# A change to a kernel

A Trainium2 kernel in Tile. Each change is traced through the code before it is run; then its result is given, and at the end why.

## The inputs

From the reference program:

~~~python
D_MODEL = 1024
BATCH = 1
SEQ = 2048
DEPTH = 1
EPS = 1e-6
CONV_WIDTH = 4
MIX_WIDTH = 2 * D_MODEL
ATT_HEAD_DIM = 64
ATT_WIDTH = MIX_WIDTH // 4
ATT_HEADS = ATT_WIDTH // ATT_HEAD_DIM
Q_BLOCK = 128
SSD_HEAD_DIM = 64
SSD_WIDTH = MIX_WIDTH // 2
SSD_HEADS = SSD_WIDTH // SSD_HEAD_DIM
SSD_GROUPS = 2
SSD_STATE = 128
SSD_CHUNK = 128
SSD_CONV_DIM = SSD_WIDTH + 2 * SSD_GROUPS * SSD_STATE
DT_MIN = 0.001
DT_MAX = 0.1
LRU_WIDTH = MIX_WIDTH // 4
LRU_BLOCKS = 8
LRU_BLOCK_DIM = LRU_WIDTH // LRU_BLOCKS
LRU_C = 8.0
IN_SIZES = (ATT_WIDTH, ATT_WIDTH, ATT_WIDTH, ATT_WIDTH, ATT_HEADS,
            SSD_WIDTH, SSD_CONV_DIM, SSD_HEADS,
            LRU_WIDTH, LRU_WIDTH)
D_IN = sum(IN_SIZES)
kernel_name = 'hymba_fox_ssd_rglru_hybrid'
_drawn_inputs = setup_inputs
def setup_inputs(seed: int = 0) -> dict:
    key = jax.random.key(seed)
    ks = jax.random.split(key, 24)
    f32 = jnp.float32
    L = DEPTH
    nrm = lambda k, s: jax.random.normal(k, s, f32)
    x = nrm(ks[0], (BATCH, SEQ, D_MODEL))
    norm_g = 1.0 + 0.05 * nrm(ks[1], (L, D_MODEL))
    w_in = nrm(ks[2], (L, D_MODEL, D_IN)) * D_MODEL ** -0.5
    q_norm_g = 1.0 + 0.05 * nrm(ks[3], (L, ATT_HEAD_DIM))
    k_norm_g = 1.0 + 0.05 * nrm(ks[4], (L, ATT_HEAD_DIM))
    forget_b = jax.random.uniform(ks[5], (L, ATT_HEADS), f32, minval=1.0, maxval=4.0)
    ssd_conv_w = nrm(ks[6], (L, CONV_WIDTH, SSD_CONV_DIM)) * CONV_WIDTH ** -0.5
    ssd_conv_b = 0.02 * nrm(ks[7], (L, SSD_CONV_DIM))
    dt0 = jnp.exp(jax.random.uniform(ks[8], (L, SSD_HEADS), f32) * (math.log(DT_MAX) - math.log(DT_MIN)) + math.log(DT_MIN))
    ssd_dt_bias = dt0 + jnp.log(-jnp.expm1(-dt0))
    ssd_a_log = jnp.log(jax.random.uniform(ks[9], (L, SSD_HEADS), f32, minval=1.0, maxval=16.0))
    ssd_d = 1.0 + 0.1 * nrm(ks[10], (L, SSD_HEADS))
    ssd_norm_g = 1.0 + 0.05 * nrm(ks[11], (L, SSD_WIDTH))
    lru_conv_w = nrm(ks[12], (L, CONV_WIDTH, LRU_WIDTH)) * CONV_WIDTH ** -0.5
    lru_conv_b = 0.02 * nrm(ks[13], (L, LRU_WIDTH))
    lru_w_a = nrm(ks[14], (L, LRU_BLOCKS, LRU_BLOCK_DIM, LRU_BLOCK_DIM)) * LRU_BLOCK_DIM ** -0.5
    lru_b_a = 0.02 * nrm(ks[15], (L, LRU_WIDTH))
    lru_w_x = nrm(ks[16], (L, LRU_BLOCKS, LRU_BLOCK_DIM, LRU_BLOCK_DIM)) * LRU_BLOCK_DIM ** -0.5
    lru_b_x = 0.02 * nrm(ks[17], (L, LRU_WIDTH))
    a_pow_c = jax.random.uniform(ks[18], (L, LRU_WIDTH), f32, minval=0.9, maxval=0.999)
    s = a_pow_c ** (1.0 / LRU_C)
    lru_lambda = jnp.log(s) - jnp.log1p(-s)
    w_out = nrm(ks[19], (L, MIX_WIDTH, D_MODEL)) * MIX_WIDTH ** -0.5
    return {'x': x, 'norm_g': norm_g, 'w_in': w_in, 'q_norm_g': q_norm_g, 'k_norm_g': k_norm_g,
            'forget_b': forget_b, 'ssd_conv_w': ssd_conv_w, 'ssd_conv_b': ssd_conv_b,
            'ssd_dt_bias': ssd_dt_bias, 'ssd_a_log': ssd_a_log, 'ssd_d': ssd_d,
            'ssd_norm_g': ssd_norm_g, 'lru_conv_w': lru_conv_w, 'lru_conv_b': lru_conv_b,
            'lru_w_a': lru_w_a, 'lru_b_a': lru_b_a, 'lru_w_x': lru_w_x, 'lru_b_x': lru_b_x,
            'lru_lambda': lru_lambda, 'w_out': w_out}
def setup_inputs(seed=0):
    import zlib
    import numpy as np
    out = dict(_drawn_inputs(seed))
    spreads = {}
    factors = {'q_norm_g': 8.0, 'k_norm_g': 8.0, 'ssd_conv_b': 3.497, 'lru_b_a': 64.0, 'lru_b_x': 52.417}
    for name, (base, spread) in spreads.items():
        noise = np.random.default_rng([zlib.crc32(name.encode()), seed]).standard_normal(out[name].shape)
        drawn = base * np.exp(spread * noise) if base else spread * noise
        out[name] = jnp.asarray(drawn.astype(out[name].dtype))
    for name, factor in factors.items():
        out[name] = (out[name] * factor).astype(out[name].dtype)
    return out
~~~

## The kernel

This version passes the check below. Parts that the changes do not touch are left out, as marked.

~~~python
from contextlib import ExitStack
import concourse.bass as bass
import concourse.tile as tile
from concourse import mybir
from concourse.masks import make_identity
from concourse._compat import with_exitstack
F32 = mybir.dt.float32
F32R = mybir.dt.float32r
I32 = mybir.dt.int32
BF16 = mybir.dt.bfloat16
AF = mybir.ActivationFunctionType
ALU = mybir.AluOpType
AX = mybir.AxisListType
PSUM = bass.MemoryType.PSUM
DRAM = bass.MemoryType.DRAM
P = 128
S = 2048
D = 1024
NT = S // P
KD = D // P
EPS = 1e-6
C_Q, C_K, C_V, C_ZA, C_F, C_ZS, C_X, C_DT, C_XL, C_ZL = (
    0, 512, 1024, 1536, 2048, 2056, 3080, 4616, 4632, 5144)
NEG = -1.0e30
NSL = 8
NQ = 4
QB = 5
FIRST = 12
RATE = 260
LEAD = 3
ZPOOL = True
LORD = "x0 x1 z0 g0 x2 z1 g1 x3 z2 z3 g2 g3"
# ... lines 33 to 38 stand in the diff
XB = 7
PB = (2, 3, 2, 1)
@with_exitstack
def hybrid_block(ctx, tc, x, norm_g, w_in, q_norm_g, k_norm_g, forget_b, ssd_conv_w, ssd_conv_b,
                 ssd_dt_bias, ssd_a_log, ssd_d, ssd_norm_g, lru_conv_w, lru_conv_b, lru_w_a,
                 lru_b_a, lru_w_x, lru_b_x, lru_lambda, w_out, out):
    nc = tc.nc
    def tpool(**kw):
        if kw.get("space") is not DRAM:
            kw["reuse_waits"] = "tile"
        return tc.tile_pool(**kw)
    V, A, G, T = nc.vector, nc.scalar, nc.gpsimd, nc.tensor
    dma = nc.sync.dma_start
    w_in = w_in[0]
    w_out = w_out[0]
# ... lines 54 to 76 stand in the diff
    ident = ctile("ident", [P, P])
    make_identity(nc, ident)
    ones = ctile("ones", [P, P])
    V.memset(ones, 1.0)
    tri = ctile("tri", [P, P])
    G.affine_select(out=tri, in_=ones, pattern=[[1, P]], compare_op=ALU.is_ge, fill=0.0,
                    base=0, channel_multiplier=-1)
    drow = ctile("drow", [P, 16])
    G.dma_start(drow, ssd_d[0:1, :].partition_broadcast(P))
# ... lines 86 to 91 left out
    dt = ctile("dt", [P, NT, 16])
    etot = ctile("etot", [P, NT, 16])
    rsn = ctile("rsn", [P, NT, 2])
    lsp = ctile("lsp", [P, 4])
    nlsp = ctile("nlsp", [P, 4])
    def rsqrt(pool, y, v, n, tag):
        i1 = pool.tile([P, n], I32, name=f"{tag}_i", tag="rs_i")
        t = pool.tile([P, n], F32, name=f"{tag}_t", tag="rs_t")
        V.tensor_scalar(i1, v.bitcast(I32), 1, None, op0=ALU.logical_shift_right)
        V.tensor_scalar(y.bitcast(I32), i1, -1.0, float(0x5F3759DF), op0=ALU.mult, op1=ALU.add)
        for _ in range(3):
            V.tensor_tensor(t, y, v, op=ALU.mult)
            V.scalar_tensor_tensor(t, t, -0.5, y, op0=ALU.mult, op1=ALU.mult)
            V.scalar_tensor_tensor(y, t, 1.5, y, op0=ALU.add, op1=ALU.mult)
# ... lines 106 to 108 left out
        A.activation(t, v, AF.Sqrt, scale=scale, bias=eps)
        V.tensor_scalar(h, v, 0.5 * scale, 0.5 * EPS, op0=ALU.mult, op1=ALU.add)
        V.reciprocal(y, t)
        V.scalar_tensor_tensor(t, y, h, y, op0=ALU.mult, op1=ALU.mult)
# ... lines 113 to 118 left out
        A.activation(e, ax, AF.Tanh, scale=1.0 / 16.0)
        V.tensor_scalar(d, e, 1.0, None, op0=ALU.add)
        V.reciprocal(d, d)
        V.tensor_scalar(e, e, -1.0, 1.0, op0=ALU.mult, op1=ALU.add)
        V.tensor_tensor(e, e, d, op=ALU.mult)
        for _ in range(3):
            V.tensor_tensor(e, e, e, op=ALU.mult)
        V.tensor_scalar(d, e, 2.0, None, op0=ALU.add)
        V.reciprocal(d, d)
        V.tensor_tensor(e, e, d, op=ALU.mult)
        V.tensor_tensor(z2, e, e, op=ALU.mult)
# ... lines 130 to 132 left out
        V.scalar_tensor_tensor(p, p, 1.0, e, op0=ALU.add, op1=ALU.mult)
        V.tensor_scalar(ax, xin, 0.0, None, op0=ALU.max)
        V.scalar_tensor_tensor(y, p, 2.0, ax, op0=ALU.mult, op1=ALU.add)
# ... lines 136 to 143 left out
    uh, ul = [], []
    for tb in range(4):
        up = upa if tb < 2 else upb
        uh.append([up.tile([P, 512], F32R, name=f"uh{tb}_{k}", tag=f"uh{tb}_{k}")
                   for k in range(KD)])
        ul.append([up.tile([P, 512], F32R, name=f"ul{tb}_{k}", tag=f"ul{tb}_{k}")
                   for k in range(KD)])
    gcount = [0]
    def weights(cols, rawp=wrp, eng=(V,)):
        n = sum(w for _, w in cols)
        i = gcount[0]
        gcount[0] += 1
        wh, wl = [], []
        for k in range(KD):
            raw = rawp.tile([P, n], F32, name=f"wr{i}_{k}", tag="wr")
            h = wp.tile([P, n], F32R, name=f"wh{i}_{k}", tag="wh")
            l = wp.tile([P, n], F32R, name=f"wl{i}_{k}", tag="wl")
            o = 0
            for c, w in cols:
                dma(raw[:, o:o + w], w_in[k * P:(k + 1) * P, c:c + w])
                o += w
            A.copy(h, raw)
            eng[k % len(eng)].tensor_tensor(l, raw, h.bitcast(F32), op=ALU.subtract)
            wh.append(h)
            wl.append(l)
        return wh, wl, n
# ... lines 170 to 176 left out
    with tpool(name="p0", bufs=2) as p0, tpool(name="p01", bufs=1) as p01, \
# ... lines 178 to 208 left out
        for nm, src in (("qg", q_norm_g), ("kg", k_norm_g)):
# ... lines 210 to 220 left out
        A.activation(p01.tile([P, 1], F32, name="tab"), eps, AF.Sqrt)
# ... lines 222 to 227 left out
                    sq = cv3.tile([P, D], BF16, name=f"sq{t}", tag="acc")
# ... lines 229 to 248 left out
        for tb in range(AHEAD):
            norm_x(tb)
        for tb in range(4):
            if tb + AHEAD < 4:
                norm_x(tb + AHEAD)
            for k in range(KD):
                pt, tag = ((psY, "Y"), (pst, "pt"))[(tb * KD + k) % 5 % 2]
                pt = pt.tile([P, 512], F32, name=f"pu{tb}_{k}", tag=tag)
# ... lines 257 to 278 left out
    def proj_tok(w, t, name):
        wh, wl, n = w
        ps = psj.tile([P, 512], F32, name=name, tag="pj")
        h, l, sl = uh[t // 4], ul[t // 4], slice(t % 4 * P, t % 4 * P + P)
        for k in range(KD):
            T.matmul(ps[:, 0:n], h[k][:, sl], wh[k], start=(k == 0), stop=False)
            T.matmul(ps[:, 0:n], h[k][:, sl], wl[k], start=False, stop=False)
            T.matmul(ps[:, 0:n], l[k][:, sl], wh[k], start=False, stop=(k == KD - 1))
        return ps
    def proj_tok2(w, t2, name, space=None):
        wh, wl, n = w
        pp, tag = space or (psj, "pj")
        ps = pp.tile([P, 2, 256], F32, name=name, tag=tag)
        for k in range(KD):
            for i in range(2):
                t = t2 * 2 + i
                h, l, sl = uh[t // 4], ul[t // 4], slice(t % 4 * P, t % 4 * P + P)
                last = k == KD - 1
                T.matmul(ps[:, i, :], h[k][:, sl], wh[k], start=(k == 0 and i == 0), stop=False,
                         skip_group_check=True)
                T.matmul(ps[:, i, :], h[k][:, sl], wl[k], start=False, stop=False,
                         skip_group_check=True)
                ins = T.matmul(ps[:, i, :], l[k][:, sl], wh[k], start=False, stop=last,
                               skip_group_check=True)
        anchor[0] = ins
        return ps
    anchor = [None, None]
    def proj_ch(w, m, tb, name):
        wh, wl, n = w
        ps = psj.tile([P, 512], F32, name=name, tag="pj")
        ms = slice(m * P, m * P + P)
# ... lines 310 to 352 stand in the diff
        if prev is None:
            G.memset(rt[:, 0:3], 0.0)
        else:
            G.tensor_copy(rt[:, 0:3], prev[:, 512:515])
        A.activation(acc, rt[:, 3:515], AF.Identity, scale=c1(wname, 3 * ntile + m),
                     bias=c1(bname, m))
        for k in range(3):
            V.scalar_tensor_tensor(acc, rt[:, k:k + 512], c1(wname, k * ntile + m), acc,
                                   op0=ALU.mult, op1=ALU.add)
        return rt
    def gates(g1):
        dtb = g1.tile([P, 16], F32, name="dtb")
        alg = g1.tile([P, 16], F32, name="alg")
        fgb = g1.tile([P, 8], F32, name="fgb")
        G.dma_start(dtb, ssd_dt_bias[0:1, :].partition_broadcast(P))
        G.dma_start(alg, ssd_a_log[0:1, :].partition_broadcast(P))
        G.dma_start(fgb, forget_b[0:1, :].partition_broadcast(P))
        xd = g1.tile([P, NT, 16], F32, name="xd")
        V.tensor_tensor(xd, dt, dtb.unsqueeze(1).broadcast_to([P, NT, 16]),
                        op=ALU.add)
        fx = g1.tile([P, NT, 8], F32, name="fx")
        V.tensor_tensor(fx, etot[:, :, 0:8], fgb.unsqueeze(1).broadcast_to([P, NT, 8]),
                        op=ALU.add)
        softplus(g1, dt.rearrange("p a b -> p (a b)"), xd.rearrange("p a b -> p (a b)"),
                 [P, 256], "spd")
        A.activation(alg, alg, AF.Exp)
        V.tensor_scalar(alg, alg, -1.0, None, op0=ALU.mult)
        adt2 = g1.tile([P, 256], F32, name="adt")
        adt = adt2.rearrange("p (a b) -> p a b", b=16)
        V.tensor_tensor(adt, dt, alg.unsqueeze(1).broadcast_to([P, NT, 16]), op=ALU.mult)
# ... lines 383 to 391 left out
        A.activation(etot.rearrange("p a b -> p (a b)"), pa[:, 0:256], AF.Exp)
        V.tensor_tensor(dec.rearrange("p a b -> p (a b)"), pa[:, 0:256], acs2,
                        op=ALU.subtract)
        A.activation(dec, dec, AF.Exp)
        V.tensor_tensor(dec, dec, dt, op=ALU.mult)
        ar = g1.tile([P, 2, P], F32, name="ar")
        for h in range(2):
            pq = psY.tile([P, 512], F32, name=f"par{h}", tag="Y")
            T.transpose(pq[:, 0:P], acs2[:, h * P:(h + 1) * P], ident)
            V.tensor_copy(ar[:, h, :], pq[:, 0:P])
        dma(acs_d.rearrange("(h c) e l -> (c e) h l", h=2), ar)
        fx2 = fx.rearrange("p a b -> p (a b)")
        V.tensor_scalar(fx2, fx2, -1.0, None, op0=ALU.mult)
        lf = g1.tile([P, P], F32, name="lf")
        softplus(g1, lf, fx2, [P, P], "spf")
        V.tensor_scalar(lf, lf, -1.0, None, op0=ALU.mult)
        pc = psY.tile([P, 512], F32, name="pc", tag="Y")
        T.matmul(pc[:, 0:P], tri, lf, start=True, stop=True)
        cc = g1.tile([P, NT, 8], F32, name="cc")
        V.tensor_copy(cc.rearrange("p a b -> p (a b)"), pc[:, 0:P])
        pc = psY.tile([P, 512], F32, name="pc2", tag="Y")
        T.matmul(pc[:, 0:P], ones, lf, start=True, stop=True)
        tt = g1.tile([P, NT, 8], F32, name="tt")
        V.tensor_copy(tt.rearrange("p a b -> p (a b)"), pc[:, 0:P])
        for t in range(1, NT):
            V.tensor_tensor(cc[:, t, :], cc[:, t, :], tt[:, t - 1, :], op=ALU.add)
            if t < NT - 1:
                V.tensor_tensor(tt[:, t, :], tt[:, t, :], tt[:, t - 1, :], op=ALU.add)
        pq = psY.tile([P, 512], F32, name="pct", tag="Y")
# ... lines 421 to 434 stand in the diff
                ll = cl.tile([P, 4], F32, name="ll")
                j = CV["lam"]
                V.tensor_scalar(ll, cv[:, j:j + 4], -1.0, None, op0=ALU.mult)
                softplus(cl, lsp, ll, [P, 4], "spl")
                V.tensor_scalar(lsp, lsp, 8.0, None, op0=ALU.mult)
                V.tensor_scalar(nlsp, lsp, -1.0, None, op0=ALU.mult)
            w = weights([(C_X + gq * 256, 256)]) if gq else wx0
            prev = [None, None]
            for tb in range(4):
                for mm in range(2):
                    m = gq * 2 + mm
                    nm = f"x{m}_{tb}"
                    ps = proj_ch(w, mm, tb, f"px{nm}")
                    acc = cv3.tile([P, 512], F32, name=f"acc{nm}", tag="acc")
                    prev[mm] = conv(rtp, ps, prev[mm], "cw", "cb", m, nm, 12, acc, str(mm))
                    th = prev[mm][:, 0:512]
                    A.activation(th, acc, AF.Tanh)
                    V.scalar_tensor_tensor(acc, th, 1.0, acc, op0=ALU.add, op1=ALU.mult)
                    ts = slice(tb * 512, tb * 512 + 512)
                    if m >= 8:
                        dma((bt_d if m < 10 else ct_d)[m % 2][:, ts], acc)
                    if m < 10:
                        pt = pst.tile([P, 4, P], F32, name=f"ptx{nm}", tag="pt")
                        for i in range(4):
                            T.transpose(pt[:, i, :], acc[:, i * P:(i + 1) * P], ident)
                        st = cvp.tile([P, 4, P], F32, name=f"st{nm}", tag="stx")
                        A.copy(st, pt)
# ... lines 462 to 470 left out
    def group_zs(gq):
        w = weights([(C_ZS + gq * 256, 256)], eng=(G, V))
        for t2 in range(8):
            ps = proj_tok2(w, t2, f"pzs{gq}_{t2}")
            zt = zp.tile([P, 2, 256], F32, name=f"zs{gq}_{t2}", tag="zs")
# ... lines 476 to 479 left out
    with tpool(name="lxs", bufs=2) as lxs, tpool(name="lp1", bufs=1) as lp1, tpool(name="lp", bufs=2) as pool:
        wbd = {}
        HB = 1024
        for m in range(4):
            w = weights([(C_XL + m * P, P), (C_ZL + m * P, P)], eng=(G, V))
            prev = [None]
            for nm, src in (("a", lru_w_a), ("x", lru_w_x)):
                wh = lp1.tile([P, P], F32R, name=f"bdh{nm}{m}", tag=f"bdh{nm}")
                wl = lp1.tile([P, P], F32R, name=f"bdl{nm}{m}", tag=f"bdl{nm}")
# ... lines 489 to 533 left out
                    pg = pst.tile([P, 512], F32, name=f"pg{k}{nm}", tag="pt")
# ... lines 535 to 573 left out
    def ssd_unit(c, g):
        u = f"{c}_{g}"
        tsl = slice(c * P, (c + 1) * P)
        hs = slice(g * 8, g * 8 + 8)
# ... lines 578 to 595 left out
        py = psY.tile([P, 512], F32, name=f"py{u}", tag="Y")
# ... lines 597 to 615 left out
        if state[g] is not None:
            po = psY.tile([P, 512], F32, name=f"po{u}", tag="Y")
# ... lines 618 to 622 left out
        V.tensor_tensor(y2, y2, zz, op=ALU.mult)
        sq = s1.tile([P, 512], F32, name=f"sqy{u}", tag="yo")
        A.activation(sq, y2, AF.Square, accum_out=rsn[:, c, g:g + 1])
        if c < NT - 1:
            pn = psY.tile([P, 512], F32, name=f"pn{u}", tag="Y")
            T.matmul(pn, bm, xe.rearrange("p h d -> p (h d)"), start=True, stop=True)
            if state[g] is None:
                st = s1.tile([P, 8, 64], F32, name=f"st{u}", tag=f"st{g}")
                V.tensor_copy(st.rearrange("p h d -> p (h d)"), pn)
            else:
                st = state[g]
                G.tensor_tensor(st, st, etot[:, c, hs].unsqueeze(2).broadcast_to([P, 8, 64]),
                                op=ALU.mult)
                V.tensor_tensor(st.rearrange("p h d -> p (h d)"), st.rearrange("p h d -> p (h d)"),
                                pn, op=ALU.add)
            state[g] = st
        def store():
            pt = psY.tile([P, 4, P], F32, name=f"pty{u}", tag="Y")
            for i in range(4):
                T.transpose(pt[:, i, :], y2[:, i * P:(i + 1) * P], ident)
            yt = s1.tile([P, 4, P], F32, name=f"yt{u}", tag="yt")
            A.copy(yt, pt)
            dma(gt_d[g][:, :, tsl].rearrange("i p t -> p i t"), yt)
        return store
    store = None
    for c in range(NT):
        for g in range(2):
            nxt = ssd_unit(c, g)
            if store is not None:
                store()
            store = nxt
    store()
    rs2 = rsn.rearrange("p a b -> p (a b)")
    V.tensor_scalar(rs2, rs2, 1.0 / 512.0, 4.0 * EPS, op0=ALU.mult, op1=ALU.add)
    rsv = s1.tile([P, NT * 2], F32, name="rsv")
    V.tensor_copy(rsv, rs2)
    rsqrt(s2, rs2, rsv, NT * 2, "rg")
# ... lines 660 to 692 stand in the diff
        tags = [f"u{p}{half}_{k}" for k in range(KD) for p in "hl"]
        for j, (k, n) in enumerate(pl):
            h = upa.tile([P, 512], F32R, name=f"woh{k}_{n}", tag=tags[2 * j])
            l = upa.tile([P, 512], F32R, name=f"wol{k}_{n}", tag=tags[2 * j + 1])
            cs = slice(n * 512, n * 512 + 512)
            row = w_out[k * P:(k + 1) * P, cs]
            if j + 1 < len(pl):
                raw = [upa.tile([P, 512], F32, name=f"wor{k}_{n}", tag=tags[2 * j + 3])]
            else:
                raw = [lastp.tile([P, 256], F32, name=f"wor{k}_{n}_{i}", tag=tag) for i in range(2)]
            m = 512 // len(raw)
            for i, r in enumerate(raw):
                dma(r, row[:, i * m:(i + 1) * m])
                hc, lc = h[:, i * m:(i + 1) * m], l[:, i * m:(i + 1) * m]
                if 4 <= k < 12:
                    g = c1("sg", k - 4)
                    A.activation(hc, r, AF.Copy, scale=g)
                    V.scalar_tensor_tensor(lc, r, g, hc.bitcast(F32), op0=ALU.mult,
                                           op1=ALU.subtract)
                else:
                    A.copy(hc, r)
                    V.tensor_tensor(lc, r, hc.bitcast(F32), op=ALU.subtract)
            ws[k, n] = (h, l)
        return ws
    with tpool(name="ap", bufs=2) as pool, tpool(name="ap1", bufs=1) as ap1, \
            tpool(name="qkp", bufs=QB) as qkp:
        for p in range(4):
            w = weights([(C_Q + p * P, P), (C_K + p * P, P)])
            for th in range(8 // NQ):
# ... lines 722 to 724 left out
                for i in range(NQ):
                    t2 = th * NQ + i
                    qk = qkp.tile([P, 2, 256], F32, name=f"qk{p}_{t2}", tag="qk")
                    qks.append(qk)
                    ps = proj_tok2(w, t2, f"pqk{p}_{t2}")
                    A.copy(qk, ps)
                    sq = ap1.tile([P, 2, 256], F32, name=f"sq{p}_{t2}", tag="sqq")
                    A.activation(sq, ps, AF.Square)
                    V.tensor_reduce(ss[:, i, :], sq.rearrange("p i (h d) -> p (i h) d", d=64),
                                    axis=AX.X, op=ALU.add)
                s2_, r2_ = (z.rearrange("p a b -> p (a b)") for z in (ss, rs))
                V.tensor_scalar(s2_, s2_, 1.0 / 64.0, EPS, op0=ALU.mult, op1=ALU.add)
                rsqrt(ap1, r2_, s2_, NQ * 8, f"rk{p}{th}")
                for i, qk in enumerate(qks):
                    t2 = th * NQ + i
                    qv = qk.rearrange("p i (h d) -> p (i h) d", d=64)
                    V.tensor_tensor(qv, qv, rs[:, i, :].unsqueeze(2).broadcast_to([P, 8, 64]),
                                    op=ALU.mult)
                    pt = pst.tile([P, 2, 256], F32, name=f"ptq{p}_{t2}", tag="pt")
                    for j in range(2):
                        for i2 in range(2):
                            T.transpose(pt[:, j, i2 * P:(i2 + 1) * P],
                                        qk[:, i2, j * P:(j + 1) * P], ident)
                    ts = slice(t2 * 256, (t2 + 1) * 256)
                    for j, (wn, gn) in enumerate((("q", "qg"), ("k", "kg"))):
                        sh = pool.tile([P, 256], F32R, name=f"sth{p}_{t2}_{j}", tag="sth")
                        sl = pool.tile([P, 256], F32R, name=f"stl{p}_{t2}_{j}", tag="stl")
                        A.activation(sh, pt[:, j, :], AF.Copy, scale=c1(gn))
                        V.scalar_tensor_tensor(sl, pt[:, j, :], c1(gn), sh.bitcast(F32),
# ... lines 754 to 880 stand in the diff
        tsl = slice(t * P, (t + 1) * P)
        mh = o2.tile([P, 4, P], F32R, name=f"mh{t}_{k0}", tag="mh")
# ... lines 883 to 894 stand in the diff
                dma(mt[:, m, :], lr_d[m][:, tsl])
        else:
            dma(mt, gt_d[kind][:, :, tsl].rearrange("i p t -> p i t"))
        A.copy(mh, mt)
        G.tensor_tensor(ml, mt, mh.bitcast(F32), op=ALU.subtract)
        return mh, ml
    def half(t, n, i, parts, xr):
        k0, kind = SEQ[i]
        mh, ml = parts
        ps = pso["P"].tile([P, 512], F32, name=f"po{t}_{n}_{k0}", tag="P")
        for j in range(4):
            yield
            h, l = ws[i][k0 + j, n]
            T.matmul(ps, mh[:, j, :], h, start=(j == 0), stop=False)
            T.matmul(ps, mh[:, j, :], l, start=False, stop=False)
            T.matmul(ps, ml[:, j, :], h, start=False, stop=(j == 3))
        for m in range(2):
            a, b = xr[:, m * 256:(m + 1) * 256], ps[:, m * 256:(m + 1) * 256]
            if kind in (0, 1):
                V.scalar_tensor_tensor(a, b, rsn[:, t, kind:kind + 1], a, op0=ALU.mult, op1=ALU.add)
            else:
                V.tensor_tensor(a, a, b, op=ALU.add)
    SEQ = ((12, "lru"), (8, 1), (4, 0), (0, "att"))
    def sweeps():
        for i in range(2):
            cur = mix(0, *SEQ[i])
            for t in range(NT):
                nxt = mix(t + 1, *SEQ[i]) if t + 1 < NT else None
                tsl = slice(t * P, (t + 1) * P)
                for n in range(2):
                    cs = slice(n * 512, n * 512 + 512)
                    xr = o2.tile([P, 512], F32, name=f"xr{t}_{n}_{i}", tag="xr")
                    dma(xr, (pt_d if i else xf)[tsl, cs])
                    yield from half(t, n, i, cur, xr)
                    dma(pt_d[tsl, cs], xr)
                cur = nxt
            ws.append(load_wo(SEQ[i + 2][0], i, o2, "mt"))
        xs = {}
        work = [(t, 2) for t in range(LEAD)]
        for t in range(NT):
            work.append((t, 3))
            if t + LEAD < NT:
                work.append((t + LEAD, 2))
        work = [(NT - 1 - t, i) for t, i in work]
        cur = mix(work[0][0], *SEQ[2])
        for w, (t, i) in enumerate(work):
            tsl = slice(t * P, (t + 1) * P)
            if i == 2:
                xs[t] = o3.tile([P, D], F32, name=f"xo{t}", tag="xo")
                dma(xs[t], pt_d[tsl, :])
            if i == 3 and cur is None:
                cur = mix(t, *SEQ[3])
            nxt = None
            for n in range(2):
                cs = slice(n * 512, n * 512 + 512)
                if n == 1 and w + 1 < len(work) and (work[w + 1][1] == 2 or "X" in pso):
                    nxt = mix(work[w + 1][0], *SEQ[work[w + 1][1]])
                yield from half(t, n, i, cur, xs[t][:, cs])
                if i == 3:
                    dma(of[tsl, cs], xs[t][:, cs])
# ... lines 955 to 965 stand in the diff
        count[0] += 1
        recent.append(ins)
        want = FIRST + count[0] * RATE // 288
        while want > count[1]:
# ... lines 970 to 982 stand in the diff
_INS = ['x', 'norm_g', 'w_in', 'q_norm_g', 'k_norm_g', 'forget_b', 'ssd_conv_w', 'ssd_conv_b',
        'ssd_dt_bias', 'ssd_a_log', 'ssd_d', 'ssd_norm_g', 'lru_conv_w', 'lru_conv_b', 'lru_w_a',
        'lru_b_a', 'lru_w_x', 'lru_b_x', 'lru_lambda', 'w_out']
_OUTS = [((1, 2048, 1024), 'float32')]
def kernel(**inputs):
    import numpy as _np
    import concourse.bacc as _bacc
    import concourse.tile as _tile
# ... lines 991 to 994 left out
    for name in _INS:
        a = _np.ascontiguousarray(inputs[name])
        arrays[f"in_{name}_dram"] = a
        args.append(nc.dram_tensor(f"in_{name}_dram", a.shape, _mybir.dt.from_np(a.dtype), kind="ExternalInput").ap())
    for i, (shape, dtype) in enumerate(_OUTS):
        dt = _mybir.dt.from_np(_np.dtype(dtype))
        args.append(nc.dram_tensor(f"out_{i}_dram", shape, dt, kind="ExternalOutput").ap())
# ... lines 1002 to 1006 left out
~~~

## The check

Each version is built for the chip and then run in the instruction-level simulator with its race detector on. The run must end, and the outputs must be finite and agree with the reference within bounds. A version can fail by a data race, a semaphore race, a deadlock, NaN or inf, wrong values, a read of memory that it has not written, or a refusal by the build. The simulator fills memory that was never written with NaN and refuses most reads of bytes that still belong to an earlier tile. Tile gives a tile its slot at its first write; tiles of one tag take their slots in the order in which the code first writes them, while other ready work may be reordered; a deadlock over slots is found when the kernel is built.

## Change 1, to the kernel above

~~~diff
--- before.py
+++ after.py
@@ -33,6 +33,7 @@
 LAG = 4
 HP = 700
 AHEAD = 1
+AVL = 2
 NDV = 3
 UP, DOWN = (0, 1, 2, 3, 4, 5, 6, 7), (7, 6, 5, 4, 3, 2, 1, 0)
 ORD = (DOWN,) + (UP,) * 6 + (DOWN,)
@@ -54,23 +55,23 @@
     xf = x[0]
     of = out[0]
     cp = ctx.enter_context(tpool(name="const", bufs=1))
-    am = ctx.enter_context(tpool(name="am", bufs=4))
     dp = ctx.enter_context(tpool(name="dram", bufs=1, space=DRAM))
     def dram(name, shape, dt=F32):
         return dp.tile(shape, dt, name=name, tag=name)
     qk_d = {(w, u, p): dram(f"{w}{u}_d{p}", [P, S])
             for w in "qk" for u in "hl" for p in range(4)}
-    v_d = [dram(f"v_d{p}", [S, 2, P]) for p in range(4)]
-    za_d = [dram(f"za_d{p}", [S, P]) for p in range(4)]
+    v_d = dram("v_d", [S, 8, P])
+    za_d = [dram(f"za_d{p}", [P, S]) for p in range(4)]
     xs_d = [dram(f"xs_d{g}", [S, 512]) for g in range(2)]
     b_d = [dram(f"b_d{g}", [S, P]) for g in range(2)]
     bt_d = [dram(f"bt_d{g}", [P, S]) for g in range(2)]
     ct_d = [dram(f"ct_d{g}", [P, S]) for g in range(2)]
     zs_d = [dram(f"zs_d{g}", [S, 512]) for g in range(2)]
     acs_d = dram("acs_d", [NT, 16, P])
-    c_d = dram("c_d", [8, NT, P])
+    c_d = dram("c_d", [8, 2, NT, P])
+    one_d = dram("one_d", [2, 512])
     gt_d = [dram(f"gt_d{g}", [4, P, S]) for g in range(2)]
-    at_d = dram("at_d", [S, 512])
+    at_d = dram("at_d", [4, P, S])
     lr_d = [dram(f"lr_d{m}", [P, S]) for m in range(4)]
     def ctile(name, shape, dt=F32):
         return cp.tile(shape, dt, name=name, tag=name)
@@ -310,43 +311,44 @@
         for k in range(KD):
             T.matmul(ps, wh[k][:, ms], uh[tb][k], start=(k == 0), stop=False)
             T.matmul(ps, wh[k][:, ms], ul[tb][k], start=False, stop=False)
-            T.matmul(ps, wl[k][:, ms], uh[tb][k], start=False, stop=(k == KD - 1))
+            ins = T.matmul(ps, wl[k][:, ms], uh[tb][k], start=False, stop=(k == KD - 1))
+        anchor[0] = ins
         return ps
-    def group_vz(pool, vpool, p):
-        cols = [(C_V + p * P, P), (C_ZA + p * P, P)]
-        if p == 0:
+    def group_v(vpool, g):
+        cols = [(C_V + g * 256, 256)]
+        if g == 0:
             cols += [(C_F, 8), (C_DT, 16)]
         w = weights(cols)
         for t2 in range(8):
-            vs = vpool.tile([P, 2, 2, P], F32R, name=f"vs{p}_{t2}", tag="qk")
-            zt = pool.tile([P, 2, P], F32, name=f"zt{p}_{t2}", tag="zt")
-            if p == 0:
-                pss = [proj_tok(w, t2 * 2 + i, f"pvz{p}_{t2 * 2 + i}")[:, 0:280].unsqueeze(1)
-                       for i in range(2)]
+            if g == 0:
+                pss = [proj_tok(w, t2 * 2 + i, f"pv{g}_{t2 * 2 + i}") for i in range(2)]
             else:
-                pss = [proj_tok2(w, t2, f"pvz{p}_{t2}")]
-                if p == 3 and t2 == 4:
+                ps = proj_tok2(w, t2, f"pv{g}_{t2}")
+                pss = [ps[:, i, :] for i in range(2)]
+            for i, ps in enumerate(pss):
+                t = t2 * 2 + i
+                vs = vpool.tile([P, 4, P], F32R, name=f"vs{g}_{t}", tag="qk")
+                pv = ps[:, 0:256].rearrange("p (h d) -> p h d", d=64)
+                A.activation(vs[:, :, 0:64], pv, AF.Copy, scale=0.5)
+                V.scalar_tensor_tensor(vs[:, :, 64:128], pv, 0.5, vs[:, :, 0:64].bitcast(F32),
+                                       op0=ALU.mult, op1=ALU.subtract)
+                if g == 0:
+                    V.tensor_copy(etot[:, t, 0:8], ps[:, 256:264])
+                    V.tensor_copy(dt[:, t, :], ps[:, 264:280])
+                dma(v_d[t * P:(t + 1) * P, g * 4:g * 4 + 4, :], vs.bitcast(F32))
+    def group_za(pool, vpool, g):
+        w = weights([(C_ZA + g * 256, 256)])
+        for tb in range(4):
+            for mm in range(2):
+                m = g * 2 + mm
+                ps = proj_ch(w, mm, tb, f"pza{m}_{tb}")
+                if g == 1 and tb == 2 and mm == 0:
                     anchor[1] = anchor[0]
-            m = 2 // len(pss)
-            for j, ps in enumerate(pss):
-                ii = slice(j * m, j * m + m)
-                pv = ps[:, :, 0:P].rearrange("p i (h d) -> p i h d", d=64)
-                A.activation(vs[:, ii, :, 0:64], pv, AF.Copy, scale=0.5)
-                V.scalar_tensor_tensor(vs[:, ii, :, 64:128], pv, 0.5,
-                                       vs[:, ii, :, 0:64].bitcast(F32), op0=ALU.mult,
-                                       op1=ALU.subtract)
-                th = (ap1 if p else pool).tile([P, m, P], F32, name=f"th{p}_{t2}_{j}",
-                                               tag="sqq")
-                A.activation(th, ps[:, :, P:2 * P], AF.Tanh, scale=0.5)
-                V.scalar_tensor_tensor(zt[:, ii, :], th, 1.0, ps[:, :, P:2 * P], op0=ALU.add,
-                                       op1=ALU.mult)
-                if p == 0:
-                    V.tensor_copy(etot[:, t2 * 2 + j, 0:8], ps[:, 0, 256:264])
-                    V.tensor_copy(dt[:, t2 * 2 + j, :], ps[:, 0, 264:280])
-            rr = slice(t2 * 256, t2 * 256 + 256)
-            dma(v_d[p][rr].rearrange("(i p) h c -> p i (h c)", p=P),
-                vs.bitcast(F32).rearrange("p i h c -> p i (h c)"))
-            dma(za_d[p][rr, :].rearrange("(i p) c -> p i c", p=P), zt)
+                th = pool.tile([P, 512], F32, name=f"th{m}_{tb}", tag="sqq")
+                A.activation(th, ps, AF.Tanh, scale=0.5)
+                zt = vpool.tile([P, 512], F32, name=f"zt{m}_{tb}", tag="qk")
+                V.scalar_tensor_tensor(zt, th, 1.0, ps, op0=ALU.add, op1=ALU.mult)
+                dma(za_d[m][:, tb * 512:(tb + 1) * 512], zt)
     def conv(pool, ps, prev, wname, bname, m, nm, ntile, acc, tag=""):
         rt = pool.tile([P, 515], F32, name=f"rt{nm}", tag="rt" + tag)
         A.copy(rt[:, 3:515], ps)
@@ -421,14 +423,19 @@
         T.transpose(pq[:, 0:P], cc.rearrange("p a b -> p (a b)"), ident)
         cr = g1.tile([P, P], F32, name="cr")
         V.tensor_copy(cr, pq[:, 0:P])
-        for t in range(NT):
-            dma(c_d[:, t, :], cr[t * 8:(t + 1) * 8, :])
+        ch = g1.tile([P, P], F32R, name="ch")
+        cl = g1.tile([P, P], F32R, name="cl")
+        V.tensor_copy(ch, cr)
+        V.tensor_tensor(cl, cr, ch.bitcast(F32), op=ALU.subtract)
+        for i, z in enumerate((ch, cl)):
+            for t in range(NT):
+                dma(c_d[:, i, t, :], z[t * 8:(t + 1) * 8, :].bitcast(F32))
     g0x = ExitStack()
     g0 = g0x.enter_context(tpool(name="g0", bufs=2))
     with tpool(name="cl", bufs=1) as cl, tpool(name="g1", bufs=1, side="right") as g1:
         for gq in range(6):
             if gq == 1:
-                group_vz(g0, g0, 0)
+                group_v(g0, 0)
             if gq == 2:
                 gates(g1)
             if gq == 3:
@@ -660,33 +667,62 @@
     sx.close()
     sgx.close()
     cx = ExitStack()
+    kc = cx.enter_context(tpool(name="kc", bufs=1, side="right"))
     kvA = cx.enter_context(tpool(name="kvA", bufs=1, side="right"))
     kq = cx.enter_context(tpool(name="kq", bufs=2, side="right"))
+    units = [(h, sb) for h in range(8) for sb in ORD[h]]
+    zm = kc.tile([P, 640], F32, name="zm")
+    G.memset(zm, 0.0)
+    G.affine_select(out=zm[:, 512:640], in_=zm[:, 512:640], pattern=[[-1, P]],
+                    compare_op=ALU.is_ge, fill=-NEG, base=0, channel_multiplier=1)
+    onr = kc.tile([P, P], F32R, name="onr")
+    V.tensor_copy(onr, ones)
+    mzs = [kc.tile([P, P], F32, name=f"mz{i}") for i in range(2)]
+    q3s = [kc.tile([P, 512], F32R, name=f"q3{i}") for i in range(2)]
+    for i in range(2):
+        G.memset(mzs[i], 0.0)
+    for i in range(4):
+        dma(one_d[:, i * P:(i + 1) * P], ones[0:2, :])
+    for q3 in q3s:
+        G.memset(q3[64:128, :].bitcast(F32), 0.0)
+        dma(q3[97:99, :].bitcast(F32), one_d)
+    k2s = {}
+    def make_k2(b):
+        k2 = (kvB if b else kvA).tile([P, S], F32R, name=f"k2{b}")
+        G.memset(k2[64:128, :].bitcast(F32), 0.0)
+        for r in (64, 96):
+            G.memset(k2[r:r + 1, :].bitcast(F32), -1.0)
+        k2s[b] = k2
+    make_k2(0)
     heads = {}
-    units = [(h, sb) for h in range(8) for sb in ORD[h]]
+    qs_ = {}
     def load_head(h):
         p, b = divmod(h, 2)
         hs = slice(b * 64, b * 64 + 64)
         pool = kvB if b else kvA
-        kh = pool.tile([P, S], F32R, name=f"kh{h}", tag="kh")
+        k2 = k2s[b]
+        kx = pool.tile([P, S], F32R, name=f"kx{h}", tag="kx")
         vv = pool.tile([P, NT, P], F32R, name=f"vv{h}", tag="vv")
-        cb = pool.tile([P, S], F32, name=f"cb{h}", tag="cb")
-        dma(cb, c_d[h:h + 1].rearrange("h t l -> h (t l)").partition_broadcast(P))
-        dma(kh[0:64, :].bitcast(F32), qk_d["k", "h", p][hs, :])
-        dma(kh[64:128, :].bitcast(F32), qk_d["k", "l", p][hs, :])
-        dma(vv.bitcast(F32), v_d[p][:, b, :].rearrange("(t p) c -> p t c", p=P))
-        heads[h] = [kh, vv, cb]
-    def load_q(h, sb):
+        dma(k2[0:64, :].bitcast(F32), qk_d["k", "h", p][hs, :])
+        dma(k2[97:99, :].bitcast(F32), c_d[h].rearrange("i t l -> i (t l)"))
+        dma(kx[0:64, :].bitcast(F32), qk_d["k", "l", p][hs, :])
+        dma(kx[64:128, :].bitcast(F32), qk_d["k", "h", p][hs, :])
+        dma(vv.bitcast(F32), v_d[:, h, :].rearrange("(t p) c -> p t c", p=P))
+        heads[h] = k2, kx, vv
+    def load_q(j):
+        h, sb = units[j]
         p, b = divmod(h, 2)
         hs = slice(b * 64, b * 64 + 64)
-        qh = kq.tile([P, 512], F32R, name=f"qh{h}_{sb}", tag="qh")
-        ql = kq.tile([P, 512], F32R, name=f"ql{h}_{sb}", tag="ql")
+        q3 = q3s[j // 2 % 2]
+        qx = kq.tile([P, 512], F32R, name=f"qx{j}", tag="qx")
         sb -= sb % 2
         qs = slice(sb * 256, sb * 256 + 512)
-        for u in range(2):
-            dma(qh[u * 64:u * 64 + 64, :].bitcast(F32), qk_d["q", "h", p][hs, qs])
-            dma(ql[u * 64:u * 64 + 64, :].bitcast(F32), qk_d["q", "l", p][hs, qs])
-        heads[h][3:] = [qh, ql]
+        for r in (64, 96):
+            G.memset(q3[r:r + 1, :].bitcast(F32), 0.0)
+        dma(q3[0:64, :].bitcast(F32), qk_d["q", "h", p][hs, qs])
+        dma(qx[0:64, :].bitcast(F32), qk_d["q", "h", p][hs, qs])
+        dma(qx[64:128, :].bitcast(F32), qk_d["q", "l", p][hs, qs])
+        qs_[j // 2] = q3, qx
     def load_wo(k0, half, lastp, tag):
         ws = {}
         pl = [(k0 + i, n) for i in range(4) for n in range(2)]
@@ -754,127 +790,155 @@
                                                op0=ALU.mult, op1=ALU.subtract)
                         dma(qk_d[wn, "h", p][:, ts], sh.bitcast(F32))
                         dma(qk_d[wn, "l", p][:, ts], sl.bitcast(F32))
-            if p > 0:
-                group_vz(pool, qkp, p)
+            if p == 1:
+                group_v(qkp, 1)
+            elif p > 1:
+                group_za(ap1, qkp, p - 2)
             if p == 2:
                 load_head(0)
-                load_q(*units[0])
+                load_q(0)
     ws = [load_wo(12, 0, wrp, "wr"), load_wo(8, 1, wrp, "wr")]
     pb.close()
     pcx = ExitStack()
-    a4 = cx.enter_context(tpool(name="a4", bufs=4))
     o2 = cx.enter_context(tpool(name="o2", bufs=2))
     o3 = cx.enter_context(tpool(name="o3", bufs=LEAD))
+    a1 = cx.enter_context(tpool(name="a1", bufs=1))
     a2 = cx.enter_context(tpool(name="a2", bufs=2))
     a3 = cx.enter_context(tpool(name="a3", bufs=3))
+    a4 = cx.enter_context(tpool(name="a4", bufs=4))
     kvB = cx.enter_context(tpool(name="kvB", bufs=1))
     psS = pcx.enter_context(tpool(name="psS", bufs=PB[0], space=PSUM))
     psT = pcx.enter_context(tpool(name="psT", bufs=PB[1], space=PSUM))
     psO = pcx.enter_context(tpool(name="psO", bufs=PB[2], space=PSUM))
     psP = pcx.enter_context(tpool(name="psP", bufs=PB[3], space=PSUM))
-    def logits(h, sb):
-        sm = a2.tile([P, 2], F32, name=f"sm{h}_{sb}", tag="sm")
-        u = {"L": [], "sm": sm}
+    make_k2(1)
+    U = [{} for _ in units]
+    def maxima(j):
+        h, sb = units[j]
+        u = U[j]
         steps = []
-        def chunk(i, c0):
-            kh, vv, cb, qh, ql = heads[h]
-            u["vv"] = vv
-            qt = sb * 2 + i
-            n = (qt + 1) * P
-            w = min(512, n - c0)
-            if c0 == 0:
-                u["L"].append(a4.tile([P, S], F32, name=f"L{h}_{qt}", tag="L"))
-                u["mx"] = am.tile([P, 1], F32, name=f"mx{h}_{qt}", tag="mx")
-            lt, mx = u["L"][i], u["mx"]
-            last = c0 + w == n
-            cc = cb[:, c0:c0 + w]
-            if last:
-                cm = a2.tile([P, 512], F32, name=f"cm{h}_{qt}", tag="cm")
-                G.affine_select(out=cm[:, 0:w], in_=cc, pattern=[[-1, w]], compare_op=ALU.is_ge,
-                                fill=-NEG, base=w - P, channel_multiplier=1)
-                cc = cm[:, 0:w]
-            qs = slice((sb % 2) * 256 + i * P, (sb % 2) * 256 + i * P + P)
-            ps = psS.tile([P, 512], F32, name=f"S{h}_{qt}_{c0}", tag="S")
-            T.matmul(ps[:, 0:w], qh[:, qs], kh[:, c0:c0 + w], start=True, stop=False)
-            T.matmul(ps[:, 0:w], ql[:, qs], kh[:, c0:c0 + w], start=False, stop=True)
-            V.tensor_tensor_reduce(lt[:, c0:c0 + w], ps[:, 0:w], cc, 1.0,
-                                   3.0e38 if c0 == 0 else mx, ALU.add, ALU.min, mx)
-            if last:
-                A.activation(lt[:, 0:n], lt[:, 0:n], AF.Exp, bias=mx, scale=-1.0,
-                             accum_out=sm[:, i:i + 1])
         def first():
-            j = units.index((h, sb))
-            if j % 2 == 0 and j > 0:
-                load_q(h, sb)
-            za = a2.tile([P, 2, 64], F32, name=f"za{h}_{sb}", tag="za")
+            if j % 2 and j + 1 < len(units):
+                load_q(j + 1)
+            za = a3.tile([64, 256], F32, name=f"za{j}", tag="za")
             u["za"] = za
             p, b = divmod(h, 2)
-            dma(za, za_d[p][sb * 256:(sb + 1) * 256, b * 64:b * 64 + 64].rearrange(
-                "(t p) c -> p t c", p=P))
+            dma(za, za_d[p][b * 64:b * 64 + 64, sb * 256:(sb + 1) * 256])
             if j % 8 == 2 and h < 7:
                 load_head(h + 1)
+        def chunk(i, c0):
+            k2 = heads[h][0]
+            q3 = qs_[j // 2][0]
+            n = (sb * 2 + i + 1) * P
+            w = min(512, n - c0)
+            nc_ = -(-n // 512)
+            o = (sb % 2) * 256 + i * P
+            col = mzs[j % 2][:, 64 + 32 * i:65 + 32 * i]
+            if c0 == 0 and nc_ > 1:
+                u["mc"] = a2.tile([P, 4], F32, name=f"mc{j}_{i}", tag="mc")
+            ps = psS.tile([P, 512], F32, name=f"S{j}_{i}_{c0}", tag="S")
+            T.matmul(ps[:, 0:w], q3[:, o:o + P], k2[:, c0:c0 + w], start=True, stop=True)
+            to = col if nc_ == 1 else u["mc"][:, c0 // 512:c0 // 512 + 1]
+            if c0 + w == n:
+                jk = a1.tile([P, 512], F32, name=f"jk{j}_{i}", tag="jk")
+                V.tensor_tensor_reduce(jk[:, 0:w], ps[:, 0:w], zm[:, 640 - w:640], 1.0, 3.0e38,
+                                       ALU.add, ALU.min, to)
+                if nc_ > 1:
+                    V.tensor_reduce(col, u["mc"][:, 0:nc_], axis=AX.X, op=ALU.min)
+            else:
+                V.tensor_reduce(to, ps, axis=AX.X, op=ALU.min)
         steps.append(first)
         for i in range(2):
             for c0 in range(0, (sb * 2 + i + 1) * P, 512):
                 steps.append(lambda i=i, c0=c0: chunk(i, c0))
-        return u, steps
-    def attend(h, sb, u, steps, fill):
-        L, sm, vv, za = u["L"], u["sm"], u["vv"], u["za"]
-        V.reciprocal(sm, sm)
-        zg = a2.tile([P, 2, 64], F32, name=f"zg{h}_{sb}", tag="zg")
-        for i in range(2):
-            G.tensor_scalar(zg[:, i, :], za[:, i, :], sm[:, i:i + 1], None,
-                            op0=ALU.mult)
-        po = psO.tile([P, 256], F32, name=f"O{h}_{sb}", tag="O")
-        nk = sb * 2 + 2
-        def av(kp, ph, pl):
-            for jj in range(2):
-                kt = kp * 2 + jj
-                ca = slice(P, 256) if kt == nk - 1 else slice(0, 256)
-                T.matmul(po[:, ca], vv[:, kt, :], ph[:, jj, ca], start=(kt == 0), stop=False)
-                T.matmul(po[:, ca], vv[:, kt, :], pl[:, jj, ca], start=False, stop=(kt == nk - 1))
-        todo = None
-        done = 0
-        for kp in range(sb + 1):
-            pt = psT.tile([P, 2, 256], F32, name=f"T{h}_{sb}_{kp}", tag="T")
-            last = kp == sb
-            ins = None
-            for jj in range(2):
-                kt = kp * 2 + jj
-                for i in range(2):
-                    if last and jj == 1 and i == 0:
-                        continue
-                    ins = T.transpose(pt[:, jj, i * P:(i + 1) * P], L[i][:, kt * P:(kt + 1) * P],
-                                      ident)
-            ph = a3.tile([P, 2, 256], F32R, name=f"ph{h}_{sb}_{kp}", tag="ph")
-            pl = a3.tile([P, 2, 256], F32R, name=f"pl{h}_{sb}_{kp}", tag="pl")
-            parts = [(slice(0, 2), slice(0, 256))] if not last else [
-                (0, slice(0, 256)), (1, slice(P, 256))]
-            for ja, ca in parts:
-                A.copy(ph[:, ja, ca], pt[:, ja, ca])
-                V.tensor_tensor(pl[:, ja, ca], pt[:, ja, ca], ph[:, ja, ca].bitcast(F32),
-                                op=ALU.subtract)
-            upto = len(steps) * (kp + 1) // (sb + 1)
-            for st in steps[done:upto]:
-                st()
-            done = upto
-            if todo is not None:
-                av(*todo)
-            todo = (kp, ph, pl)
-            fill(ins)
-        av(*todo)
-        os_ = a2.tile([P, 256], F32, name=f"os{h}_{sb}", tag="os")
-        A.copy(os_, po)
-        pf = psO.tile([P, 256], F32, name=f"pf{h}_{sb}", tag="O")
-        ats = a2.tile([P, 2, 64], F32, name=f"ats{h}_{sb}", tag="ats")
-        for i in range(2):
-            T.transpose(pf[:, i * P:(i + 1) * P], os_[:, i * P:(i + 1) * P], ident)
-        fs = a2.tile([P, 2, 2, 64], F32, name=f"fs{h}_{sb}", tag="os")
-        A.copy(fs.rearrange("p i u c -> p (i u c)"), pf)
-        G.tensor_tensor(ats, fs[:, :, 0, :], fs[:, :, 1, :], op=ALU.add)
-        G.tensor_tensor(ats, ats, zg, op=ALU.mult)
-        dma(at_d[sb * 256:(sb + 1) * 256, h * 64:(h + 1) * 64].rearrange("(i p) c -> p i c", p=P),
-            ats)
+        return steps
+    def flip(j):
+        h, sb = units[j]
+        q3 = qs_[j // 2][0]
+        o = (sb % 2) * 256
+        pm = psS.tile([P, P], F32, name=f"pm{j}", tag="S")
+        T.transpose(pm[0:97, :], mzs[j % 2][:, 0:97], ident)
+        A.copy(q3[64:65, o:o + P], pm[64:65, :])
+        A.copy(q3[96:97, o + P:o + 256], pm[96:97, :])
+    def score(j, kp):
+        h, sb = units[j]
+        u = U[j]
+        k2, kx, vv = heads[h]
+        q3, qx = qs_[j // 2]
+        o = (sb % 2) * 256
+        last = kp == sb
+        n = 384 if last else 512
+        pt = psT.tile([P, 512], F32, name=f"T{j}_{kp}", tag="T")
+        for jj in range(2):
+            ks = slice((kp * 2 + jj) * P, (kp * 2 + jj + 1) * P)
+            qs = slice(o + P if last and jj else o, o + 256)
+            ps = pt[:, 256 * jj:256 * jj + qs.stop - qs.start]
+            T.matmul(ps, k2[:, ks], q3[:, qs], start=(jj == 0), stop=False, skip_group_check=True)
+            ins = T.matmul(ps, kx[:, ks], qx[:, qs], start=False, stop=True, skip_group_check=True)
+        e = a4.tile([P, 512], F32, name=f"e{j}_{kp}", tag="e")
+        A.activation(e[:, 0:n], pt[:, 0:n], AF.Exp, scale=-1.0)
+        if last:
+            ev = e.rearrange("p (a b) -> p a b", b=256)[:, :, 0:P]
+            G.affine_select(out=ev, in_=ev, pattern=[[0, 2], [1, P]], compare_op=ALU.is_ge,
+                            fill=0.0, base=0, channel_multiplier=-1)
+        ph = a4.tile([P, 512], F32R, name=f"ph{j}_{kp}", tag="ph")
+        pl = a4.tile([P, 512], F32R, name=f"pl{j}_{kp}", tag="pl")
+        A.copy(ph[:, 0:n], e[:, 0:n])
+        V.tensor_tensor(pl[:, 0:n], e[:, 0:n], ph[:, 0:n].bitcast(F32), op=ALU.subtract)
+        u[kp] = ph, pl
+        if not last:
+            if kp == 0:
+                u["acc"] = e
+            elif kp == 1:
+                acc = a2.tile([P, 512], F32, name=f"ac{j}", tag="ac")
+                G.tensor_tensor(acc, u["acc"], e, op=ALU.add)
+                u["acc"] = acc
+            else:
+                G.tensor_tensor(u["acc"], u["acc"], e, op=ALU.add)
+            return ins
+        if sb > 0:
+            w = a2.tile([P, 256], F32, name=f"w{j}", tag="w")
+            G.tensor_tensor(w, u["acc"][:, 0:256], u["acc"][:, 256:512], op=ALU.add)
+            G.tensor_tensor(w, w, e[:, 0:256], op=ALU.add)
+        else:
+            w = e
+        G.tensor_tensor(w[:, P:256], w[:, P:256], e[:, 256:384], op=ALU.add)
+        u["ah"] = a2.tile([P, 256], F32R, name=f"ah{j}", tag="ah")
+        u["al"] = a2.tile([P, 256], F32R, name=f"al{j}", tag="al")
+        A.copy(u["ah"], w[:, 0:256])
+        G.tensor_tensor(u["al"], w[:, 0:256], u["ah"].bitcast(F32), op=ALU.subtract)
+        return ins
+    def av(j, kp):
+        h, sb = units[j]
+        u = U[j]
+        vv = heads[h][2]
+        if kp == 0:
+            u["O"] = psO.tile([P, 512], F32, name=f"O{j}", tag="O")
+        po = u["O"]
+        ph, pl = u.pop(kp)
+        for jj in range(2):
+            kt = kp * 2 + jj
+            qs = slice(P if kp == sb and jj else 0, 256)
+            cs = slice(256 * jj, 256 * jj + 256 - qs.start)
+            T.matmul(po[:, qs], vv[:, kt, :], ph[:, cs], start=(kt == 0), stop=False,
+                     skip_group_check=True)
+            T.matmul(po[:, qs], vv[:, kt, :], pl[:, cs], start=False, stop=(kt == 2 * sb + 1),
+                     skip_group_check=True)
+    def finish(j):
+        h, sb = units[j]
+        u = U[j]
+        po = u["O"]
+        T.matmul(po[:, 256:512], onr, u["ah"], start=False, stop=False, skip_group_check=True)
+        T.matmul(po[:, 256:512], onr, u["al"], start=False, stop=True, skip_group_check=True)
+        tm = a2.tile([64, 256], F32, name=f"tm{j}", tag="tm")
+        zr = a2.tile([64, 256], F32, name=f"zr{j}", tag="zr")
+        A.copy(tm, po[64:128, 0:256])
+        V.reciprocal(zr, po[0:64, 256:512])
+        G.tensor_tensor(zr, zr, u["za"], op=ALU.mult)
+        V.tensor_tensor(tm, po[0:64, 0:256], tm, op=ALU.add)
+        V.tensor_tensor(tm, tm, zr, op=ALU.mult)
+        p, b = divmod(h, 2)
+        dma(at_d[p][b * 64:b * 64 + 64, sb * 256:(sb + 1) * 256], tm)
     pt_d = dram("pt_d", [S, D])
     pso = {"P": psP}
     def mix(t, k0, kind):
@@ -883,12 +947,9 @@
         ml = o2.tile([P, 4, P], F32R, name=f"ml{t}_{k0}", tag="ml")
         mt = o2.tile([P, 4, P], F32, name=f"mt{t}_{k0}", tag="mt")
         if kind == "att":
-            dma(mt.rearrange("p i c -> p (i c)"), at_d[tsl, :])
-            src = pso["X"].tile([P, 4, P], F32, name=f"px{t}_{k0}", tag="X")
-            for i in range(4):
-                T.transpose(src[:, i, :], mt[:, i, :], ident)
-            A.copy(mh, src)
-            V.tensor_tensor(ml, src, mh.bitcast(F32), op=ALU.subtract)
+            dma(mt, at_d[:, :, tsl].rearrange("i p t -> p i t"))
+            A.copy(mh, mt)
+            V.tensor_tensor(ml, mt, mh.bitcast(F32), op=ALU.subtract)
             return mh, ml
         if kind == "lru":
             for m in range(4):
@@ -955,11 +1016,12 @@
             cur = nxt
     filler = sweeps()
     with tc.high_priority(offset=HP), tc.issue_after(anchor[1].ins):
-        cur, steps = logits(*units[0])
+        steps = maxima(0)
         for j, st in enumerate(steps):
             st()
             for _ in range(FIRST * (j + 1) // len(steps) - FIRST * j // len(steps)):
                 next(filler)
+        flip(0)
     count = [0, FIRST]
     recent = []
     def fill(ins):
@@ -970,13 +1032,34 @@
             count[1] += 1
             with tc.issue_after(recent[max(0, len(recent) - 1 - LAG)].ins):
                 next(filler)
-    for i, (h, sb) in enumerate(units):
-        nxt, steps = logits(*units[i + 1]) if i + 1 < len(units) else (None, [])
-        attend(h, sb, cur, steps, fill)
-        cur = nxt
+    tasks = [(j, kp) for j, (h, sb) in enumerate(units) for kp in range(sb + 1)]
+    begin = [tasks.index((j, 0)) for j in range(len(units))]
+    at = {}
+    for j in range(1, len(units)):
+        a, b = max(0, begin[j - 1] - 1), begin[j] - 1
+        st = maxima(j)
+        for i, f in enumerate(st):
+            at.setdefault(a + i * (b - a) // len(st), []).append(f)
+    flips = {begin[j] - 1: j for j in range(1, len(units))}
+    for i in range(len(tasks) + AVL + 1):
+        ins = None
+        if i < len(tasks):
+            ins = score(*tasks[i])
+            if i in flips:
+                flip(flips[i])
+            for f in at.get(i, ()):
+                f()
+        if 0 <= i - AVL < len(tasks):
+            av(*tasks[i - AVL])
+        if i > AVL:
+            j, kp = tasks[i - AVL - 1]
+            if kp == units[j][1]:
+                finish(j)
+        if ins is not None:
+            fill(ins)
     pcx.close()
-    pso["P"] = cx.enter_context(tpool(name="psP2", bufs=5, space=PSUM))
-    pso["X"] = cx.enter_context(tpool(name="psX", bufs=3, space=PSUM))
+    pso["P"] = cx.enter_context(tpool(name="psP2", bufs=6, space=PSUM))
+    pso["X"] = True
     for _ in filler:
         pass
     cx.close()
~~~

### Trace

1. The hunks in order.
 - Constants: `AVL = 2` is new.
 - DRAM: `v_d` becomes one [S,8,P] tensor, `za_d` and `at_d` become channel-major, `c_d` gains a high/low axis, `one_d` is new, and pool `am` goes.
 - Projections: `proj_ch` sets `anchor[0]`. `group_vz` splits into `group_v` and `group_za`, both using tags `qk` and `sqq`.
 - `gates`: splits `cr` into `ch` and `cl`.
 - Setup: adds `kc`, `zm`, `onr`, `mzs`, `q3s`, `k2s`; `load_head` and `load_q` are rewritten.
 - Attention: `logits`/`attend` become `maxima`, `flip`, `score`, `av`, `finish`, over psS, psT and psO.
 - `mix`: reads `at_d` without transposes.
 - Driver: a task list with lagged `av` and `finish`; `psP2` takes 6 banks.

2. DRAM producers. `group_v(g0, 0)` writes heads 0 to 3 of `v_d`, and `group_v(qkp, 1)` at p=1 writes heads 4 to 7. `load_head(0)` follows at p=2. `group_za` runs at p=2 and p=3 and covers m = 0..3. Its [P,512] `zt` and `vs` [P,4,P] have the 2 KiB size of tag `qk`. `c_d[:, i, t, :]` receives [8,128] for 2 × 16 pairs, so `c_d[h]` is full. `one_d` gets 4 × 128 columns before `q3[97:99]` reads it. `anchor[1]` is set in `group_za` with g=1, ahead of `issue_after(anchor[1].ins)`. These close.

3. Do all 128 rows of `k2` and `q3` have values? Rows 64..127 are zeroed, 64 and 96 of `k2` are -1, 97..98 carry c high and low, and 0..63 are the loaded k high part. `q3` has ones in 97..98 and zero in 64 and 96 until `flip`. Engine starts are 64 or 96, and only a DMA starts at 97. The product is qh·kh + c − m, and `kx`/`qx` add kl·qh + kh·ql. The algebra matches the old logits. The minimum omits the low terms; the same m divides out between numerator and sum.

4. `flip(j)` transposes 97 columns of `mzs`: column 64 gives row 64, column 96 gives row 96. The other columns were zeroed. For an even/odd pair, `o` is 0 or 256, so the flip of one unit leaves zeros in the other's columns, and `maxima` of the second still sees no m. Closed by the `o` offsets.

5. Driver order. Head 0 has 36 tasks: `begin` = 0, 8, 15, ..., 35, then 36, 37, 39 for units 8, 9, 10. For j=1, a=0 and b=7, so maxima land in tasks 0..6 and the flip at 7. For j=8, a=34, b=35: all maxima at 34, flip at 35, first score at 36. For j=9 they are at 35, flip at 36. Every flip follows its maxima and precedes its scores.

6. Does `load_head` take a slot too soon? Unit 10's `first` runs at i=36 and calls `load_head(2)` into kvA's single `vv` slot, while `av(tasks[34])` and `av(tasks[35])` still read head 0's `vv`, later in code order. The new DMA must wait for those matmuls. They need `ph`/`pl` already produced at 34 and 35, and O6/O7; O7 takes O5's slot, finished at i=35. None needs head 2, so no cycle exists and the DMA is merely delayed.

7. The same question for `ah`, two slots: ah7 at 35, ah8 at 36, ah9 at 38, with `finish(7)` issued after score 38. Its matmuls need ah7, al7, `onr` and O7, not ah9. `za9` at 35 wants za6's slot, freed by `finish(6)` at 37, again independent of za9. `ph`/`pl` with four slots cover a lag of two. No cycle appears.

8. PSUM. In `score`, start is set for jj=0 only; it clears the bank's bits, so the jj=1 columns overwrite first and then add, as the Trainium skill's PSUM page states. `av` starts once at kt=0, and `finish` first writes columns 256..511 with clear bits, then adds. Banks at the time: 2+3+2+1 = 8; afterwards 6 at most. `tm` and `zr` read one PSUM operand each. GpSimd operands (`e`, `acc`, `w`, `zr`, `za`) are all SBUF.

9. Last-task geometry. With kp=sb, `pt` columns are 0..255 and 256..383; `n` is 384. `ev` picks 0..127 and 256..383, the two diagonal blocks, kept where query ≥ key. `w` adds 256..383 to the second query half. For sb=0, `w = e` is changed only after `ph` and `pl` read it, and Tile orders that. The sums are right.

10. What does the exp see before that mask? The lines are `A.activation(e[:, 0:n], pt[:, 0:n], AF.Exp, scale=-1.0)` and only then `G.affine_select(out=ev, ...)`. The old kernel put 1e30 into the masked logits before exp, which gave 0. In the new code m is the minimum over causal keys only (`zm` excludes the rest), so future keys in the diagonal block have no upper bound on m − S.

11. Numbers for that. `q_norm_g` and `k_norm_g` are multiplied by 8. With 64 normalised dimensions the dot product has a spread near 8·8·8 = 512; with the customary 1/8 scale (the constant lines are left out) it is about 64. Query 0 has one causal key and 127 masked keys in its block. The largest masked logit is about 2.5 spreads above zero, about 160, and c moves future keys further in the same direction, since their forget decay is inverted. The fp32 exp overflows near 88.7. Across 8 heads and 16 diagonal blocks many early rows exceed this, so `e` receives inf.

12. Does the mask close it? `affine_select` replaces those elements by 0.0 before `ph`, `pl` and the sums, so the output itself could remain finite if selection discards inf cleanly. The intermediate inf is nevertheless written by the activation. The Trainium skill states that exp's special result for +Inf is +Inf and says nothing that clamps a large finite input below it.

13. Space. kvA stays at three 8 KiB tiles; `kc` adds about 8 KiB, while `kq` loses 4 KiB and `zt` 2 KiB. Four 8 KiB `L` tiles leave before the new a4 tags of 24 KiB. The total cannot be formed here.

14. Weighing. Slot reuse, bank bits, flips and DRAM producers close. The open fault is exp of unmasked future logits, met in the first diagonal block of nearly any head on every schedule. The forecast is an inf on the way; the doubt is whether an inf that the select then removes counts against the run.

Verdict before the run: it produces NaN or inf (chance of passing: 40 in 100).

### Result

The version produced NaN or inf.

~~~text
NonfiniteError: dt.float32@T3_4_14322_set:[[512, 128], [1, 384]]_acted has 2 nonfinite elements, 0.004069010416666666%
~~~

## Trying a fix

Steps 10 to 12 found this. `T3_4` with 384 columns is `pt` at j=3, kp=sb=4: the diagonal task, whose exp runs before `affine_select`. The 0.00407% is 2 of 128 × 384 elements. The check counts the intermediate inf, so the mask must precede exp.

~~~diff
--- before.py
+++ after.py
@@ -877,9 +877,12 @@
             ins = T.matmul(ps, kx[:, ks], qx[:, qs], start=False, stop=True, skip_group_check=True)
         e = a4.tile([P, 512], F32, name=f"e{j}_{kp}", tag="e")
-        A.activation(e[:, 0:n], pt[:, 0:n], AF.Exp, scale=-1.0)
         if last:
+            V.tensor_copy(e[:, 0:n], pt[:, 0:n])
             ev = e.rearrange("p (a b) -> p a b", b=256)[:, :, 0:P]
             G.affine_select(out=ev, in_=ev, pattern=[[0, 2], [1, P]], compare_op=ALU.is_ge,
-                            fill=0.0, base=0, channel_multiplier=-1)
+                            fill=-NEG, base=0, channel_multiplier=-1)
+            A.activation(e[:, 0:n], e[:, 0:n], AF.Exp, scale=-1.0)
+        else:
+            A.activation(e[:, 0:n], pt[:, 0:n], AF.Exp, scale=-1.0)
         ph = a4.tile([P, 512], F32R, name=f"ph{j}_{kp}", tag="ph")
         pl = a4.tile([P, 512], F32R, name=f"pl{j}_{kp}", tag="pl")
~~~

The masked places now hold 1e30 before exp, so they become 0 as in the old kernel; causal places stay bounded by the minimum up to the omitted low terms and rounding. No tile or bank is added. The VectorE copy and GpSimd select form one dependency chain on `e`, which Tile orders. What remains is a later fault that the early stop hid, in head changes or in the final accuracy. Chance of passing: 83 in 100.

The patched version passed the check.

The patched version passed: no nonfinite element was met, and the outputs agree with the reference. It was not run on a chip. The patch removes the inf that the check reports, since no masked logit reaches the exp. On diagonal tasks it alters the order of mask and exp, the fill value of the select, and adds a copy to `e`, which the exp now reads in place of `pt`; it keeps every other part of the change. On diagonal tasks the exp now waits for the `V.tensor_copy` and the select; other tasks are as before.

## Why change 1 failed

The deciding rule comes from the check: a nonfinite result of an activation fails the run, even where a later select would replace it. A minimum over causal keys bounds only causal logits, so the exp's argument on the masked keys needs a mask or a bound of its own. The earlier kernel was protected by `cm`, which carried 1e30 into the logits before the exp.

On a chip the select overwrites the masked places of both diagonal blocks with 0.0 before `ph`, `pl` and the sums read `e`, so likely only the checker objects; not run.

The trace in hindsight. Steps 10 and 11 decided it, by the real cause. Step 11's spread of 64 rests on a left-out scale, a guess.

Step 14, "met in the first diagonal block of nearly any head", does not hold for head 0 if it means the first issued, and the run stopped before it could test the other heads: the report names unit 3, whose diagonal tile is the fourth issued in head 0 (after `T0_7`, `T1_6`, `T2_5`; each holds two diagonal blocks). The tile of query 0, unit 7 in head 0, comes later in the order, so the report does not test step 11's claim about early rows.

Step 1, "both using tags `qk` and `sqq`", is false: `group_v` uses `qk` but not `sqq`; of the two, only `group_za` uses `sqq`. Nothing later rests on it.

Step 3, "The algebra matches the old logits", is false: the old `ql` times `kh` included the low-by-low product, since both tiles filled all 128 rows. `kx`/`qx` omit it, a precision-level loss that the patched version keeps and that stays within the check's bounds.

Step 12, "says nothing that clamps a large finite input below it", is false: the Trainium skill's page "ScalarE: Activation LUTs" names a clamp of out-of-range inputs among the work of the profile stage. In the simulator the exp still gave nonfinite elements.

Step 13 left space open; the build reached simulation.

To carry over. When a causal mask moves from before an exp to after it while the subtracted extreme covers causal keys only, bound the exp's argument on the masked keys. Under this check an inf that an activation produces counts even if a later select erases it.
